# A change to a kernel

A Trainium2 kernel in Tile. Each change is traced through the code before it is run; then its result is given, and at the end why.

## The inputs

From the reference program:

~~~python
D_MODEL = 2048
BATCH = 1
SEQ = 256
DEPTH = 2
CHUNK = 64
N_META = 16
N_A_LAYERS = DEPTH // 2
N_B_LAYERS = DEPTH - N_A_LAYERS
SSD_EXPAND = 2
SSD_D_INNER = SSD_EXPAND * D_MODEL
SSD_HEADDIM = 64
SSD_HEADS = SSD_D_INNER // SSD_HEADDIM
SSD_GROUPS = 8
SSD_HEADS_PER_GROUP = SSD_HEADS // SSD_GROUPS
SSD_STATE = 128
SSD_CONV = 4
SSD_CONV_DIM = SSD_D_INNER + 2 * SSD_GROUPS * SSD_STATE
SSD_IN_DIM = SSD_D_INNER + SSD_CONV_DIM + SSD_HEADS
SB_HEAD_DIM = 128
SB_HEADS = D_MODEL // SB_HEAD_DIM
SB_WIDTH = SB_HEADS * SB_HEAD_DIM
Q_BLOCK = 128
FFN_HIDDEN = -(-8 * D_MODEL // (3 * 256)) * 256
EPS = 1e-6
kernel_name = "yoco_ssd_stickbreaking_hybrid"
_drawn_inputs = setup_inputs
def setup_inputs(seed: int = 0) -> dict:
    key = jax.random.key(seed)
    ks = jax.random.split(key, 24)
    f32 = jnp.float32
    def nrm(k, shape, scale):
        return jax.random.normal(k, shape, f32) * scale
    x = nrm(ks[0], (BATCH, SEQ, D_MODEL), 1.0)
    meta_tokens = nrm(ks[1], (N_META, D_MODEL), 1.0)
    norm_mix = 1.0 + nrm(ks[2], (DEPTH, D_MODEL), 0.02)
    norm_ffn = 1.0 + nrm(ks[3], (DEPTH, D_MODEL), 0.02)
    ssd_in_proj = nrm(ks[4], (N_A_LAYERS, D_MODEL, SSD_IN_DIM), D_MODEL ** -0.5)
    ssd_conv_w = nrm(ks[5], (N_A_LAYERS, SSD_CONV, SSD_CONV_DIM), SSD_CONV ** -0.5)
    ssd_conv_b = nrm(ks[6], (N_A_LAYERS, SSD_CONV_DIM), 0.02)
    dt0 = jnp.exp(jax.random.uniform(ks[7], (N_A_LAYERS, SSD_HEADS), f32,
                                     math.log(1e-3), math.log(1e-1)))
    ssd_dt_bias = dt0 + jnp.log(-jnp.expm1(-dt0))
    ssd_a_log = jnp.log(jax.random.uniform(ks[8], (N_A_LAYERS, SSD_HEADS), f32, 1.0, 16.0))
    ssd_d = 1.0 + nrm(ks[9], (N_A_LAYERS, SSD_HEADS), 0.02)
    ssd_norm = 1.0 + nrm(ks[10], (N_A_LAYERS, SSD_D_INNER), 0.02)
    ssd_out_proj = nrm(ks[11], (N_A_LAYERS, SSD_D_INNER, D_MODEL), SSD_D_INNER ** -0.5)
    kv_norm = 1.0 + nrm(ks[12], (D_MODEL,), 0.02)
    w_kv = nrm(ks[13], (D_MODEL, 2 * SB_WIDTH), D_MODEL ** -0.5)
    sb_w_q = nrm(ks[14], (N_B_LAYERS, D_MODEL, SB_WIDTH), D_MODEL ** -0.5)
    sb_w_o = nrm(ks[15], (N_B_LAYERS, SB_WIDTH, D_MODEL), SB_WIDTH ** -0.5)
    ffn_gate_up = nrm(ks[16], (DEPTH, D_MODEL, 2 * FFN_HIDDEN), D_MODEL ** -0.5)
    ffn_down = nrm(ks[17], (DEPTH, FFN_HIDDEN, D_MODEL), FFN_HIDDEN ** -0.5)
    final_norm = 1.0 + nrm(ks[18], (D_MODEL,), 0.02)
    return {"x": x, "meta_tokens": meta_tokens, "norm_mix": norm_mix, "norm_ffn": norm_ffn,
            "ssd_in_proj": ssd_in_proj, "ssd_conv_w": ssd_conv_w, "ssd_conv_b": ssd_conv_b,
            "ssd_dt_bias": ssd_dt_bias, "ssd_a_log": ssd_a_log, "ssd_d": ssd_d,
            "ssd_norm": ssd_norm, "ssd_out_proj": ssd_out_proj, "kv_norm": kv_norm,
            "w_kv": w_kv, "sb_w_q": sb_w_q, "sb_w_o": sb_w_o, "ffn_gate_up": ffn_gate_up,
            "ffn_down": ffn_down, "final_norm": final_norm}
def setup_inputs(seed=0):
    import zlib
    import numpy as np
    out = dict(_drawn_inputs(seed))
    spreads = {}
    factors = {'norm_ffn': 3.654,
     'ssd_d': 4.469,
     'ssd_norm': 3.376,
     'kv_norm': 19.421,
     'final_norm': 8.083}
    for name, (base, spread) in spreads.items():
        noise = np.random.default_rng([zlib.crc32(name.encode()), seed]).standard_normal(out[name].shape)
        drawn = base * np.exp(spread * noise) if base else spread * noise
        out[name] = __import__('jax').numpy.asarray(drawn.astype(out[name].dtype))
    for name, factor in factors.items():
        out[name] = (out[name] * factor).astype(out[name].dtype)
    return out
~~~

## The kernel

This version passes the check below. Parts that the changes do not touch are left out, as marked.

~~~python
from contextlib import ExitStack
import concourse.bass as bass
import concourse.tile as tile
from concourse import mybir
F32 = mybir.dt.float32
F32R = mybir.dt.float32r
AF = mybir.ActivationFunctionType
ALU = mybir.AluOpType
PSUM = bass.MemoryType.PSUM
DRAM = bass.MemoryType.DRAM
P = 128
D = 2048
KD = D // P
SEQ = 256
META = 16
T = SEQ + META
G = 8
HPG = 8
HD = 64
NH = G * HPG
DI = 4096
GT = DI // G // P
FF = 5632
KF = FF // P
CONV = 4
EPS = 1e-6
WC = 8
LC = 8
BLK = [(0, 128), (128, 256), (256, 272)]
QRY = [(0, 128), (128, 272)]
OQ = 128
SCALE = 128 ** -0.5
NEG = -1e30
FILLERS = 4
WAKE = 10
TP = 320
PARTS = [(0, 24), (24, KF)]
PAD = {"u": 0, "uq": 64, "y": 0, "ob": 0, "hid": 0, "sa": 16}
RUNS = [(0, 5), (5, 11), (11, 16), (16, 22)]
SLOTS = [35, 48]
BC = 256
NG = D // (2 * BC)
SHIFT = 48
RAW = 5
TT = 3
START = 1
BEGIN = 2
LAG = 3
KEEP = 0.6
LQ = 2
PIECES = [(k, 1) for k in range(4)] + [(k, 2) for k in range(4, KD, 2)]
def trunk(tc, a, out):
    nc = tc.nc
    V, S, PE = nc.vector, nc.scalar, nc.tensor
    pin = tc.keep_in_program_order
    with tc.tile_pool(name="const", bufs=1) as cp, \
            tc.tile_pool(name="wt", bufs=1) as wp, \
            tc.tile_pool(name="st", bufs=2) as sp, \
            tc.tile_pool(name="dram", bufs=1, space=DRAM) as dp, \
            tc.tile_pool(name="pp", bufs=4, space=PSUM) as pp, \
            tc.tile_pool(name="pr", bufs=1, space=PSUM) as prp:
        uctx = ExitStack()
        upool = uctx.enter_context(tc.tile_pool(name="up", bufs=1, side="right"))
        h = cp.tile([P, KD, T], F32, name="h")
        cp.tile([P, 24], F32, name="room")
        gam = cp.tile([P, 5, KD], F32, name="gam")
# ... lines 67 to 69 left out
        cw = upool.tile([P, CONV + 1, 48], F32, name="cw")
        gd = upool.tile([P, 2, 32], F32, name="gd")
        hd = upool.tile([NH, 2], F32, name="hd")
        ones = cp.tile([P, P], F32, name="ones")
        V.memset(ones, 1.0)
        oner = cp.tile([P, P], F32R, name="oner")
        V.tensor_copy(oner, ones)
        epst = cp.tile([P, 1], F32, name="epst")
        V.memset(epst, EPS)
        warm = cp.tile([P, 1], F32, name="warm")
        S.activation(warm, epst, AF.Identity)
        ident = cp.tile([P, P], F32, name="ident")
# ... lines 82 to 84 left out
        causal = upool.tile([P, T - OQ], F32, name="causal")
# ... lines 86 to 88 left out
        sel = upool.tile([P, P], F32, name="sel")
# ... lines 90 to 93 left out
        def nm(s):
            uid[0] += 1
            return f"{s}_{uid[0]}"
        def load(src, k0, n, m=P):
            raw = wp.tile([P, LC, P], F32, tag="raw", name=nm("raw"), bufs=RAW)
            b0 = k0 // LC * LC
            b1 = min(b0 + LC, src.shape[0] // (P * m))
            piece = src[b0 * P * m:b1 * P * m].rearrange("(p k c) -> p k c", p=P, c=m)
            nc.sync.dma_start(raw[:, :n, :m], piece[:, k0 - b0:k0 - b0 + n, :])
            return raw
        def high():
            return wp.tile([P, WC * P + 64], F32R, tag="hi", name=nm("hi"), bufs=5)
        def low():
            return wp.tile([P, WC * P + 64], F32R, tag="lo", name=nm("lo"), bufs=4)
        def halves(raw, n, m=P):
            hi, lo = [t[:, :WC * P].rearrange("p (k c) -> p k c", c=P) for t in (high(), low())]
            S.copy(hi[:, :n, :m], raw[:, :n, :m])
            V.tensor_tensor(out=lo[:, :n, :m], in0=raw[:, :n, :m],
                            in1=hi[:, :n, :m].bitcast(F32), op=ALU.subtract)
            return hi, lo
        def pair(pool, K, n, pad, step, tail=0, **kw):
            t = pool.tile([P, pad + 2 * K * step + tail], F32R, **kw)
            t = t[:, pad:pad + 2 * K * step].rearrange("p (s k t) -> p s k t", s=2, t=step)
            return [t[:, i, :, :n] for i in range(2)]
        def mac(ps, hi, lo, j, x, k, first, last, m=P):
            n = x[0].shape[-1]
            wh, wl, xh, xl = hi[:, j, :m], lo[:, j, :m], x[0][:, k, :], x[1][:, k, :]
            PE.matmul(ps[:, :n], wh, xl, start=first, stop=False)
            PE.matmul(ps[:, :n], wh, xh, start=False, stop=False)
            PE.matmul(ps[:, :n], wl, xh, start=False, stop=last)
        def beat(hi, lo, x):
            b = prp.tile([P, 512], F32, tag="pr", name=nm("beat"))
            for w, s in ((hi, 0), (hi, 1), (lo, 0)):
                PE.matmul(b[:, :P], w[:, 0, :], x[s][:, 0, :P], start=True, stop=True)
        def project(src, x, m=P, o=None, then=None, beats=False):
            K = x[0].shape[1]
            if o is None:
                o = pp.tile([P, 512], F32, tag="pp", name=nm("pp"))
# ... lines 132 to 144 left out
        def project_block(srcs, x, then=None):
            K = x[0].shape[1]
            pss = [pp.tile([P, 512], F32, tag="pp", name=nm("pp")) for _ in srcs]
            for k0 in range(0, K, WC):
                c = min(WC, K - k0)
                for ps, src in zip(pss, srcs):
                    hi, lo = halves(load(src, k0, c), c)
                    for j in range(c):
                        mac(ps, hi, lo, j, x, k0 + j, k0 + j == 0, k0 + j == K - 1)
                    pump()
                if k0 == 0 and then:
                    then()
            return pss
        def times(dst, ps, r):
            V.tensor_tensor(out=dst, in0=ps[:, :r.shape[-1]], in1=r, op=ALU.mult)
        def residual(hm, ps):
            V.tensor_tensor(out=hm, in0=ps[:, :hm.shape[-1]], in1=hm, op=ALU.add)
        def split_scaled(dst, k, src, gcol):
            S.activation(dst[0][:, k, :], src, AF.Identity, scale=gcol)
            V.scalar_tensor_tensor(out=dst[1][:, k, :], in0=src, scalar=gcol,
                                   in1=dst[0][:, k, :].bitcast(F32),
                                   op0=ALU.mult, op1=ALU.subtract)
        def sumsq(acc, src, first):
            n = src.shape[-1]
            if first:
                S.activation(acc, src, AF.Square)
            else:
                sq = sp.tile([P, T], F32, tag="sq", name=nm("sq"))
                S.activation(sq[:, :n], src, AF.Square)
                V.tensor_tensor(out=acc, in0=acc, in1=sq[:, :n], op=ALU.add)
        def rstd(dst, acc, width, whole=True):
            n = acc.shape[-1]
            ps = prp.tile([P, 512], F32, tag="pr", name=nm("pr"))
            if whole:
                PE.matmul(ps[:, :n], ones, acc, start=True, stop=True)
            else:
                hl = [sp.tile([P, T], F32R, tag="sq", name=nm("hl"))[:, :n] for _ in range(2)]
                S.copy(hl[0], acc)
                V.tensor_tensor(out=hl[1], in0=acc, in1=hl[0].bitcast(F32), op=ALU.subtract)
                for i in range(2):
                    PE.matmul(ps[:, :n], oner, hl[i], start=i == 0, stop=i == 1)
            sd = sp.tile([P, T], F32, tag="ms", name=nm("sd"), bufs=1)[:, :n]
            S.activation(sd, ps[:, :n], AF.Sqrt, bias=epst, scale=1.0 / width)
            V.reciprocal(dst, sd)
        side = []
        def pump(steps=1):
            while side and steps:
                if next(side[0], True):
                    side.pop(0)
                steps -= 1
        rB = cp.tile([P, T], F32, name="rB")
        acc = cp.tile([P, T], F32, name="acc")
        u = pair(upool, KD, T, PAD["u"], TP, 24, tag="u", name="u0")
        first = [pp.tile([P, 512], F32, tag="pp", name=nm("pp")) for _ in range(GT)]
        wake = prp.tile([P, 512], F32, tag="pr", name="wake")
        for i in range(WAKE):
            PE.matmul(wake[:, :P], ones, ones, start=True, stop=True)
        def piece_h(k, c):
            if k > 1:
                nc.sync.dma_start(h[:, k:k + c, :], a["hT"][:, k:k + c, :])
        def piece_w(k, c):
            raw = wp.tile([P, LC, P], F32, tag="raw", name=nm("raw"), bufs=RAW)
            piece = a["w_first"][k * GT * P * P:(k + c) * GT * P * P]
            nc.sync.dma_start(raw[:, :GT * c], piece.rearrange("(p m c) -> p m c", p=P, c=P))
            return raw
        def split_piece(k, c):
            for i in range(k, k + c):
                split_scaled(u, i, h[:, i, :], gam[:, 0, i:i + 1])
        def mac_piece(k, c, raw):
            hi, lo = halves(raw, GT * c)
            for m in range(GT):
                for i in range(c):
                    mac(first[m], hi, lo, c * m + i, u, k + i, k + i == 0, k + i == KD - 1)
        def square_piece(k, c):
            for i in range(k, k + c):
                sumsq(acc, h[:, i, :], i == 0)
        AHEAD = 7
# ... lines 222 to 238 left out
        with tc.tile_pool(name="ssd0", bufs=1) as q0, \
                tc.tile_pool(name="ptr", bufs=1, space=PSUM) as ptp, \
                tc.tile_pool(name="py", bufs=2, space=PSUM) as pyp, \
                ExitStack() as ctx:
            xins = []
            for i in range(4):
                xi = q0.tile([P, T + CONV - 1], F32, name=f"xin{i}")
                V.memset(xi[:, :CONV - 1], 0.0)
                xins.append(xi)
            cumD = dp.tile([NH, T], F32, name="cumD")
            cumT = q0.tile([P, 2, NH], F32, name="cumT")
            dtT = q0.tile([P, 2, NH], F32, name="dtT")
            R = GT * META
            cumR = q0.tile([P, NH], F32, name="cumR")
            dtR = q0.tile([P, NH], F32, name="dtR")
            own = q0.tile([P, GT, META], F32, name="own")
# ... lines 255 to 258 left out
            wT = q0.tile([P, NH], F32, name="wT")
            q0.tile([P, 32], F32, name="gap")
            ybuf = [pair(q0, 2 * GT, T, PAD["y"], TP, name=f"y{i}") for i in range(2)]
            with tc.tile_pool(name="dtp", bufs=1) as dq:
                psd = ptp.tile([P, 512], F32, tag="pt", name=nm("pt"))[:, :T]
# ... lines 264 to 277 left out
                def ahead(ct):
                    early[ct] = project(a["w_in"][32 + ct], u, o=pyp.tile([P, 512], F32, tag="py", name=nm("pe")))
                ahead(32)
                v = dq.tile([NH, T], F32, name="v")
# ... lines 282 to 285 left out
                e = dq.tile([NH, T], F32, name="e")
                S.activation(e, v, AF.Abs)
                S.activation(e, e, AF.Exp, scale=-1.0)
                den = dq.tile([NH, T], F32, name="den")
# ... lines 290 to 292 left out
                s2 = dq.tile([NH, T], F32, name="s2")
# ... lines 294 to 302 left out
                dt = dq.tile([NH, T], F32, name="dt")
                V.scalar_tensor_tensor(out=dt, in0=den, scalar=2.0, in1=v,
                                       op0=ALU.mult, op1=ALU.add)
                na = dq.tile([NH, 1], F32, name="na")
                S.activation(na, hd[:, 1:2], AF.Exp)
                da = dq.tile([NH, T], F32, name="da")
                V.tensor_scalar(da, dt, na, -1.0, ALU.mult, ALU.mult)
                cum = dq.tile([NH, T], F32, name="cum")
                one = dq.tile([NH, T - OQ], F32, name="one")
# ... lines 312 to 317 left out
                rep = dq.tile([NH, 2, GT, META], F32, name="rep")
                pt = ptp.tile([P, 512], F32, tag="pt", name=nm("pt"))
# ... lines 320 to 329 left out
                pl = prp.tile([P, 512], F32, tag="pr", name=nm("pl"))
# ... lines 331 to 334 left out
            q1 = ctx.enter_context(tc.tile_pool(name="ssd1", bufs=1))
            q2 = ctx.enter_context(tc.tile_pool(name="ssd2", bufs=2))
            cnt = [0]
            silus = []
            xlast = q1.tile([P, P], F32, name="xlast")
            elast = [q1.tile([P, GT, 2, META], F32, name=f"elast{i}") for i in range(2)]
            for z in (xlast, *elast):
                nc.gpsimd.memset(z, 0.0)
            def conv_tile(ct, dst, ready=None):
# ... lines 344 to 348 left out
                ca = q2.tile([P, T], F32, tag="ca", name=nm("ca"))
# ... lines 350 to 355 left out
            def ssd_project(g):
                xc = q2.tile([P, GT, T], F32, tag="xc", name=nm("xc"))
                bc = q2.tile([P, 2, T], F32, tag="bc", name=nm("bc"))
                zs = q2.tile([P, GT, T], F32, tag="zs", name=nm("zs"))
                def gate_tile(j):
                    zt = q2.tile([P, T], F32, tag="zt", name=nm("zt"))
                    times(zt, gates0.pop(0) if gates0 else project(a["w_in"][GT * g + j], u), rB)
                    silus.append(S.activation(zs[:, j, :], zt, AF.Silu))
                    pump()
# ... lines 365 to 378 left out
            def head_bcast(t, n, g):
                return t[:n, HPG * g:HPG * (g + 1)].unsqueeze(2).to_broadcast([n, HPG, HD])
            def ssd_scan(g, bc, xc, zs):
                gh = slice(HPG * g, HPG * (g + 1))
                xd, gm = [None] * 2, [None] * 2
                def transposed(b, pool, tag):
                    b0, b1 = BLK[b]
                    pt = pool.tile([P, 512], F32, tag=tag, name=nm("pt"))
                    for j in range(GT):
                        PE.transpose(pt[:, j * P:(j + 1) * P], xc[:, j, b0:b1], ident)
                    return pt.rearrange("p (h d) -> p h d", d=HD)
                def scaled(ph, t, tag):
                    x = q1.tile([P, HPG, HD], F32, tag=tag, name=nm("x"))
                    V.tensor_tensor(out=x, in0=ph, in1=head_bcast(t, P, g), op=ALU.mult)
                    return x
                def load_decay(b):
                    c0, c1 = QRY[b]
                    et = q2.tile([P, HPG, c1 - c0], F32, tag="et", name=nm("et"))
                    nc.sync.dma_start(et, cumD[gh, c0:c1].partition_broadcast(P))
                    gm[b] = et
                def fall(b):
                    for i in range(HPG):
                        c = HPG * g + i
                        S.activation(gm[b][:, i, :], gm[b][:, i, :], AF.Relu, scale=-1.0, bias=cumT[:, b, c:c + 1])
                def mix(b):
                    V.tensor_tensor(out=gm[b], in0=gm[b],
                                    in1=cbd[b].unsqueeze(1).to_broadcast(list(gm[b].shape)), op=ALU.mult)
                def rows_bcast(t):
                    return t[:R, gh].unsqueeze(2).to_broadcast([R, HPG, META])
# ... lines 408 to 412 left out
                ef = q2.tile([P, GT, T - OQ], F32, tag="ef", name=nm("ef"), bufs=1)
# ... lines 414 to 416 left out
                ke = q2.tile([P, P // META, META], F32, tag="ke", name=nm("ke"), bufs=1)
                S.copy(ke, bc[:, 0, 256:].unsqueeze(1).to_broadcast([P, P // META, META]))
                xe = q2.tile([P, GT, META], F32, tag="xe", name=nm("xe"), bufs=1)
                S.copy(xe, xc[:, :, 256:])
                pc = pyp.tile([P, 512], F32, tag="py", name=nm("pc"))
# ... lines 422 to 425 left out
                pl = prp.tile([P, 512], F32, tag="pr", name=nm("pt"))
                PE.transpose(pl[:R, :P], xe.rearrange("p j t -> p (j t)"), ident)
                cb = q2.tile([P, 416], F32, tag="cb", name=nm("cb"), bufs=1)
                V.tensor_tensor(out=cb[:, 0:128], in0=pc[:, 0:128], in1=causal[:, :128], op=ALU.mult)
                V.tensor_tensor(out=cb[:, 272:416], in0=pc[:, 272:416], in1=causal, op=ALU.mult)
                cl = q2.tile([P, GT, META], F32, tag="cl", name=nm("cl"), bufs=1)[:R]
# ... lines 432 to 457 left out
                ga = upool.tile([P, T], F32, tag="ga", name=nm("ga"))
                pys = [pool.tile([P, 512], F32, tag=tag, name=nm("py"))
# ... lines 460 to 474 left out
                for j in (2, 3, 0, 1):
                    py, c = pys[j], GT * g + j
                    yt = q2.tile([P, T], F32, tag="yt", name=nm("yt"))
# ... lines 478 to 485 left out
                rg = upool.tile([P, T], F32, tag="rg", name=nm("rg"))
# ... lines 487 to 496 left out
            def out_project(g0, u_next):
                last = u_next is not None
                def finish(m, ps):
                    residual(h[:, m, :], ps)
                    if last:
                        split_scaled(u_next, m, h[:, m, :], gam[:, 2, m:m + 1])
                        sumsq(acc, h[:, m, :], m == 0)
                for m in range(KD):
                    src = a["w_out"][m, GT * g0 * P * P:GT * (g0 + 2) * P * P]
                    finish(m, project(src, ybuf[g0 // 2 % 2]))
                    if m > 1 and (m % 2 or g0 == 4):
                        pump()
# ... lines 509 to 515 left out
            out_project(6, u)
        def tile_pair(gu, m, u, pre, then=None, beats=False):
            return pre.pop(0) if pre else project(gu[m], u, then=then, beats=beats)
        def ffn0(u, finish):
            with tc.tile_pool(name="ffn0", bufs=1) as fp, \
                    tc.tile_pool(name="fft0", bufs=2) as ft:
                gu, dn = a["w_gu"][0], a["w_down"]
                pre = project_block([gu[0], gu[KF], gu[1], gu[KF + 1]], u, lambda: rstd(rB, acc, D))
                for f0, f1 in PARTS:
                    hid = pair(fp, PARTS[0][1], T, PAD["hid"], TP, tag="hid", name=nm("hid0"))
                    hid = [v[:, :f1 - f0] for v in hid]
                    for m in range(f0, f1):
                        gt = ft.tile([P, T], F32, tag="gt", name=nm("gt"))
                        times(gt, tile_pair(gu, m, u, pre), rB)
                        S.activation(gt, gt, AF.Silu)
                        ut = ft.tile([P, T], F32, tag="ut", name=nm("ut"))
# ... lines 532 to 543 left out
        def finish0(m, ps):
            if m == 0:
                ukv[0] = pair(upool, KD, T, PAD["u"], TP, 24, tag="u", name="ukv")
            residual(h[:, m, :], ps)
            split_scaled(ukv[0], m, h[:, m, :], gam[:, 4, m:m + 1])
            sumsq(acc, h[:, m, :], m == 0)
# ... lines 550 to 552 left out
        vpool = vctx.enter_context(tc.tile_pool(name="vp", bufs=1))
        with tc.tile_pool(name="att1", bufs=1) as b1p, \
                tc.tile_pool(name="att2", bufs=2) as b2p, \
                tc.tile_pool(name="psa", bufs=3, space=PSUM) as pap:
# ... lines 557 to 561 left out
            W = L0 + L1
            mask = b1p.tile([P, W], F32, name="mask")
# ... lines 564 to 567 left out
            reset = b1p.tile([P, W], F32, name="reset")
            nc.gpsimd.memset(reset, 0.0)
            nc.gpsimd.memset(reset[:, L0 - 1:L0], 1.0)
            SET = 4
            own = b1p.tile([P, 2 * SET, META], F32, name="own")
# ... lines 573 to 577 left out
            sss = [b1p.tile([P, SET, 2, META], F32, name=f"ss{i}") for i in range(2)]
            for z in sss:
                nc.gpsimd.memset(z, 0.0)
            def shared(tag, w=META):
                return b2p.tile([P, SET, 2, w], F32, tag=tag, name=nm(tag))
            def flat(t):
                return t.rearrange("p h b k -> p (h b k)")
            def attend(m, kT, qT, vT, vs, ss, pk):
                i = m % SET
                S.copy(vs[:, i], vT.rearrange("p (b k) -> p b k", k=P)[:, 1:, :META])
                psc = pap.tile([P, 512], F32, tag="at", name=nm("psc"))
                PE.matmul(psc[:, :L0], qT[:, 0:128], kT[:, :L0], start=True, stop=True)
                PE.matmul(psc[:, L0:W], qT[:, 128:256], kT, start=True, stop=True)
                sc = b2p.tile([P, 2, T], F32, tag="sc", name=nm("sc"))
# ... lines 592 to 594 left out
                kp = b2p.tile([P, W], F32, tag="kp", name=nm("kp"))
                S.activation(kp, sc, AF.Sigmoid, scale=-SCALE)
                S.activation(sc, sc, AF.Sigmoid, scale=SCALE)
                tl = b2p.tile([P, 2, T], F32, tag="tl", name=nm("tl"), bufs=1)
# ... lines 599 to 606 left out
                pt = prp.tile([P, 512], F32, tag="pr", name=nm("pt"))
                for b in range(2):
                    pin(PE.transpose(pt[:, b * P:(b + 1) * P], vT[:, b * P:(b + 1) * P], ident))
                vb = b2p.tile([P, 2 * P], F32, tag="vb", name=nm("vb"))
                pb = pap.tile([P, 512], F32, tag="at", name=nm("pb"))
                for b, c in enumerate((0, L0, L0 + P)):
                    pin(PE.transpose(pb[:, b * P:(b + 1) * P], sc[:, c:c + P], ident))
                ab = b2p.tile([P, 3 * P], F32, tag="ab", name=nm("ab"))
# ... lines 615 to 619 left out
                if i == SET - 1:
                    vsT = b1p.tile([P, P], F32, tag="vsT", name=nm("vsT"))
                    S.copy(vsT, pt[:, 256:384])
                    bd = b1p.tile([P, 2 * SET, META], F32, tag="bd", name=nm("bd"))
# ... lines 624 to 626 left out
                po = pap.tile([P, 512], F32, tag="at", name=nm("po"))
# ... lines 628 to 642 left out
            def key(m):
                kT = b2p.tile([P, T], F32, tag="kT", name=nm("kT"))
                times(kT, pre.pop(0) if pre else project(a["w_kv"][m], ukv), rB)
                return kT
            def value(m):
                vT = b2p.tile([P, 3 * P], F32, tag="vT", name=nm("vT"), bufs=3)
                times(vT[:, :T], pre.pop(0) if pre else project(a["w_kv"][KD + m], ukv), rB)
                return vT
            def query(m):
                qT = b2p.tile([P, SEQ], F32, tag="qT", name=nm("qT"))
                times(qT, project(a["w_q"][m], uq), rB[:, META:])
                return qT
            def others(m):
                for k in (m - 3, m - 1, m - 2):
                    if 0 <= k < len(heads):
                        next(heads[k], None)
# ... lines 659 to 670 left out
            def rest():
                yield
                others(KD + 1)
                yield
                others(KD + 2)
            side.append(rest())
            u = pair(vpool, KD, SEQ, PAD["uq"], SEQ, tag="v", name="u2")
            def finish_o(m, ps):
                hm = h[:, m, META:]
                residual(hm, ps)
                split_scaled(u, m, hm, gam[:, 3, m:m + 1])
                sumsq(acc[:, META:], hm, m == 0)
# ... lines 683 to 687 left out
        with tc.tile_pool(name="ffn1", bufs=1) as fp, \
                tc.tile_pool(name="fft1", bufs=2) as ft, \
                tc.tile_pool(name="psx", bufs=1, space=PSUM) as pxp:
            gu, dn = a["w_gu"][1], a["w_dn"]
            fp.tile([P, PAD["sa"]], F32, name="shift")
            r = rB[:, META:]
            res = [h[:, 4 * g:4 * g + 4, :].rearrange("p k t -> p (k t)")[:, :4 * BC].rearrange("p (b c) -> p b c", c=BC)
                   for g in range(NG)]
            ss = cp.tile([P, 2, NG], F32, name="ss")
            rt = cp.tile([P, 2], F32, name="rt")
            def bank(i):
                if i == 3:
                    return prp.tile([P, 512], F32, tag="pr", name=nm("x3")).rearrange("p (b c) -> p b c", c=BC)
                return pxp.tile([P, 512], F32, tag=f"x{i}", name=nm("x")).rearrange("p (b c) -> p b c", c=BC)
            def quarter():
                return fp.tile([P, 4, BC], F32, tag="tt", name=nm("tt"), bufs=TT)
            def short(ps):
                for i in (1, 0):
                    pin(PE.matmul(ps, u[0][:, 0, PAD["sa"]:PAD["sa"] + P], u[i][:, 0, :P], start=True, stop=True,
                                  skip_group_check=True))
            def turn(gs, roots):
                banks = []
                for g in gs:
                    for b in range(2):
                        ps = bank(2 * (g % 2) + b)
                        for i in range(4):
                            pin(PE.transpose(ps[:, i // 2, i % 2 * P:(i % 2 + 1) * P],
                                             h[:, 4 * g + i, META + b * P:META + (b + 1) * P], ident))
                        banks.append((g, b, ps))
                rp = pp.tile([P, 512], F32, tag="pp", name=nm("rp"))
                if roots:
                    for b in range(2):
                        pin(PE.transpose(rp[:, b * P:(b + 1) * P], r[:, b * P:(b + 1) * P], ident))
                    V.tensor_copy(rt, rp[:, :2 * P:P])
                short(rp[:, 2 * P:3 * P])
                for g, b, ps in banks:
                    S.copy(res[g][:, 2 * b:2 * b + 2], ps)
            slots = {}
            def slot(part):
                if part not in slots:
                    t = fp.tile([P, 2 * SLOTS[part % 2] * P], F32R, tag=f"sa{part % 2}", name=nm("sa"))
                    t = t.rearrange("p (s b t) -> p s b t", s=2, t=P)
                    slots[part] = [t[:, 0], t[:, 1]]
                return slots[part]
            def where(j):
                part = [i for i, (a0, a1) in enumerate(RUNS) if a0 <= j < a1][0]
                w = 8 if part == len(RUNS) - 1 else 7
                return part, w, (j - RUNS[part][0]) * w
            def keep(j, up):
                part, w, at = where(j)
                hi, lo = slot(part)
                n = w - 4
                V_ = up[:, 4 - n:]
                S.copy(hi[:, at:at + n], V_)
                sm = ft.tile([P, 4, P], F32, tag="sm", name=nm("sm"), bufs=1)
                V.tensor_tensor(out=sm[:, 0], in0=up[:, 0], in1=up[:, 3], op=ALU.add)
                V.tensor_tensor(out=sm[:, 2], in0=up[:, 0], in1=up[:, 1], op=ALU.subtract)
                V.tensor_tensor(out=sm[:, 1], in0=sm[:, 0], in1=up[:, 1], op=ALU.subtract)
                V.tensor_tensor(out=sm[:, 3], in0=up[:, 2], in1=sm[:, 1], op=ALU.subtract)
                V.tensor_tensor(out=lo[:, at:at + n], in0=V_, in1=hi[:, at:at + n].bitcast(F32), op=ALU.subtract)
                S.copy(hi[:, at + n:at + w], sm)
                V.tensor_tensor(out=lo[:, at + n:at + w], in0=sm, in1=hi[:, at + n:at + w].bitcast(F32), op=ALU.subtract)
            def blocks(t):
                return t[:, SHIFT:SHIFT + 4 * BC].rearrange("p (b c) -> p b c", c=BC)
            def split(src, n, own=False):
                lo = fp.tile([P, 3 * BC + 64], F32R, tag="lq", name=nm("lq"), bufs=LQ) if own else low()
                lo = lo[:, SHIFT:SHIFT + n * BC].rearrange("p (b c) -> p b c", c=BC)
                hi = blocks(high())
                S.copy(hi[:, :n], src[:, :n])
                return hi, lo
            def less(src, w, n):
                V.tensor_tensor(out=w[1][:, :n], in0=src[:, :n], in1=w[0][:, :n].bitcast(F32), op=ALU.subtract)
            def three(ps, st, b, w, c, first, last):
                for x, y, f, l in ((0, 1, first, False), (0, 0, False, False), (1, 0, False, last)):
                    PE.matmul(ps, st[x][:, b], w[y][:, c], start=f, stop=l, skip_group_check=True)
            def fetch(g, j):
                raw = wp.tile([P, LC, P], F32, tag="raw", name=nm("raw"), bufs=RAW)
                nc.sync.dma_start(raw, dn[g, j].rearrange("(p k c) -> p k c", p=P, c=P))
                return raw.rearrange("p (b k) c -> p b (k c)", b=4)
            def quad(xs, g, j, first, last):
                _, w, at = where(j)
                st = slot(where(j)[0])
                at += w - 7
                raw = fetch(g, j)
                t = quarter()
                w1 = split(raw, 3, True)
                V.tensor_tensor(out=t[:, 0:2], in0=raw[:, 3:4].to_broadcast([P, 2, BC]), in1=raw[:, 0:2], op=ALU.subtract)
                V.tensor_tensor(out=t[:, 2], in0=raw[:, 1], in1=t[:, 0], op=ALU.subtract)
                V.tensor_tensor(out=t[:, 3], in0=raw[:, 2], in1=t[:, 2], op=ALU.subtract)
                less(raw, w1, 3)
                w2 = split(t, 4)
                less(t, w2, 4)
                if first and g == 0:
                    short(xs[3][:, 1, :P])
                for ps, b, w, c, f in ((xs[3][:, 0], 0, w1, 0, True), (xs[0][:, 0], 1, w1, 2, True),
                                       (xs[2][:, 0], 6, w1, 1, True), (xs[2][:, 1], 2, w2, 3, False),
                                       (xs[1][:, 0], 3, w2, 0, True), (xs[0][:, 1], 4, w2, 2, False),
                                       (xs[1][:, 1], 5, w2, 1, False)):
                    three(ps, st, at + b, w, c, first and f, last)
            def whole(g, j):
                raw = fetch(g, j)
                w1 = split(raw, 4)
                less(raw, w1, 4)
                return w1
            def products(cs, j, w1, t, c, first, last):
                _, w, at = where(j)
                st = slot(where(j)[0])
                b1, b2 = ((1, 2), (0, 3))[t]
                c1, c2 = ((0, 2), (3, 1))[c]
                three(cs[t][:, c], st, at + b1, w1, c1, first and c == 0, False)
                three(cs[t][:, c], st, at + b2, w1, c2, False, last)
            def plain(cs, g, j, first, last):
                w1 = whole(g, j)
                for t in range(2):
                    for c in range(2):
                        products(cs, j, w1, t, c, first, last)
            def gather(xs, g):
                e, f = quarter(), quarter()
                S.copy(f[:, 3], xs[3][:, 0])
                V.tensor_tensor(out=f[:, 0], in0=xs[0][:, 1], in1=f[:, 3], op=ALU.add)
                V.tensor_tensor(out=e[:, 0], in0=xs[0][:, 0], in1=f[:, 3], op=ALU.add)
                V.tensor_tensor(out=f[:, 1:3], in0=xs[1], in1=f[:, 0:1].to_broadcast([P, 2, BC]), op=ALU.add)
                V.tensor_tensor(out=e[:, 3], in0=xs[1][:, 0], in1=f[:, 2], op=ALU.add)
                V.tensor_tensor(out=e[:, 1:3], in0=xs[2], in1=f[:, 1:3], op=ALU.add)
                for t in range(2):
                    c = slice(2 * t, 2 * t + 2)
                    V.scalar_tensor_tensor(out=res[g][:, c], in0=e[:, c], scalar=rt[:, t:t + 1], in1=res[g][:, c],
                                           op0=ALU.mult, op1=ALU.add)
            def collect(cs, g, t):
                c = slice(2 * t, 2 * t + 2)
                V.scalar_tensor_tensor(out=res[g][:, c], in0=cs[t], scalar=rt[:, t:t + 1], in1=res[g][:, c],
                                       op0=ALU.mult, op1=ALU.add)
            def weight(g):
                gf = ft.tile([P, 4, P], F32, tag="up", name=nm("gf"), bufs=1).rearrange("p k c -> p (k c)")
                nc.sync.dma_start(gf, a["gfin"][2 * BC * g:2 * BC * (g + 1)].partition_broadcast(P))
                return gf
            def flat(g, t):
                return res[g].rearrange("p b c -> p (b c)")[:, 2 * BC * t:2 * BC * (t + 1)]
            def square(g, t):
                junk = quarter().rearrange("p b c -> p (b c)")[:, :2 * BC]
                S.activation(junk, flat(g, t), AF.Square, accum_out=ss[:, t, g:g + 1])
            def weigh(g, t, gf):
                V.tensor_tensor(out=flat(g, t), in0=flat(g, t), in1=gf, op=ALU.mult)
            def run(part, g):
                j0, j1 = RUNS[part]
                x = [bank(i) for i in range(4)]
                for j in range(j0, j1):
                    quad(x, g, j, j == j0, j == j1 - 1)
                    if j == j1 - 1:
                        gather(x, g)
                    yield j
            work = [(p, g) for p in range(len(RUNS) - 1) for g in range(NG)]
            total = sum(RUNS[p][1] - RUNS[p][0] for p, g in work)
            going, due, spent, ready = [None, 0], [0.0], [0], [0]
            def step():
                if going[0] is None:
                    if not work:
                        return False
                    p, g = work[0]
                    going[0], going[1] = run(p, g), RUNS[p][0]
                if going[1] >= ready[0] or made[going[1]] + LAG > ticks[0] and not ended:
                    return False
                p, g = work[0]
                next(going[0])
                going[1] += 1
                spent[0] += 1
                if going[1] == RUNS[p][1]:
                    going[0] = None
                    work.pop(0)
                    due[0] -= 1.0
                return True
            ticks, made, ended = [0], [], []
            def tick():
                ticks[0] += 1
                i = ticks[0]
                if i in (3, 5):
                    turn((0, 1) if i == 3 else (2, 3), i == 3)
                if i > BEGIN:
                    left = total - spent[0] + len(work) + KEEP * (KF // 2 - len(made))
                    due[0] = min(due[0] + left / max(4 * KF - 8 - i, 4), 1.2)
                if due[0] >= 0.99 and step():
                    due[0] -= 1
            pre = project_block([gu[0], gu[KF], gu[1], gu[KF + 1]], u, lambda: rstd(r, acc[:, META:], D))
            ticks[0] = 0
            for m in range(KF):
                gt = ft.tile([P, SEQ], F32, tag="gt", name=nm("gt"), bufs=1)
                fresh = not pre
                times(gt, tile_pair(gu, m, u, pre, tick, beats=m == 2), r)
                S.activation(gt, gt, AF.Silu)
                if fresh:
                    tick()
                if m % 2 == 0:
                    up = ft.tile([P, 4, P], F32, tag="up", name=nm("up"), bufs=1)
                ut = tile_pair(gu, KF + m, u, pre, tick)
                dst = up[:, 2:4] if m % 2 else up[:, 1::-1]
                V.tensor_tensor(out=dst, in0=ut[:, :SEQ].rearrange("p (b t) -> p b t", b=2),
                                in1=gt.rearrange("p (b t) -> p b t", b=2), op=ALU.mult)
                if m % 2:
                    keep(m // 2, up)
                    due[0] -= KEEP
                if fresh:
                    tick()
                if m % 2:
                    ready[0] = m // 2 + 1
                    made.append(ticks[0])
            ended.append(True)
            while step():
                pass
            j0, j1 = RUNS[-1]
            def pbank():
                return [pp.tile([P, 512], F32, tag="pp", name=nm("pp")).rearrange("p (b c) -> p b c", c=BC) for _ in range(2)]
            def done(g, cs=None):
                gf = weight(g)
                for t in range(2):
                    if cs:
                        collect(cs, g, t)
                    square(g, t)
                    weigh(g, t, gf)
            sd = cp.tile([P, 2, 2], F32, name="sd")
            def scale(g, t, eng):
                y = flat(g, t)
                if eng is S:
                    S.activation(y, y, AF.Identity, scale=sd[:, t, 1:2])
                else:
                    V.tensor_scalar(y, y, sd[:, t, 1:2], None, ALU.mult)
                nc.sync.dma_start(out[:, t, 2 * BC * g:2 * BC * (g + 1)], y)
            def root(t):
                V.tensor_reduce(out=sd[:, t, 0:1], in_=ss[:, t], axis=mybir.AxisListType.X, op=ALU.add)
                S.activation(sd[:, t, 1:2], sd[:, t, 0:1], AF.Sqrt, bias=epst, scale=1.0 / D)
                V.reciprocal(sd[:, t, 1:2], sd[:, t, 1:2])
            def feed(make, g):
                cs = make()
                for j in range(j0, j1):
                    if g:
                        plain(cs, g, j, j == j0, j == j1 - 1)
                    else:
                        quad(cs, g, j, j == j0, j == j1 - 1)
                    yield cs
            f0, f1, f2 = feed(lambda: [bank(i) for i in range(4)], 0), feed(pbank, 1), feed(pbank, 2)
            for f in (f1, f1, f0, f1, f0, f1, f0, f1, f0, f1, f0):
                x = next(f)
                if f is f1:
                    c1 = x
            c2 = next(f2)
            x = next(f0)
            next(f2)
            done(1, c1)
            next(f2)
            gather(x, 0)
            next(f2)
            done(0)
            for _ in f2:
                pass
            c3 = pbank()
            for j in range(j0, j1 - 4):
                plain(c3, 3, j, j == j0, False)
            held = [(j, whole(3, j)) for j in range(j1 - 4, j1)]
            for t in range(2):
                for c in range(2):
                    for j, w1 in held:
                        products(c3, j, w1, t, c, False, j == j1 - 1)
                    if t == 0 and c == 0:
                        done(2, c2)
                if t == 0:
                    gf = weight(3)
                    S.activation(warm, ss[:, 1, 2:3], AF.Sqrt)
                    collect(c3, 3, 0)
                    square(3, 0)
                    weigh(3, 0, gf)
                    root(0)
                    for g, e in ((0, V), (1, S), (2, V), (3, S)):
                        scale(g, 0, e)
            collect(c3, 3, 1)
            square(3, 1)
            weigh(3, 1, gf)
            root(1)
            for g, e in ((0, V), (1, S), (2, V), (3, V)):
                scale(g, 1, e)
        vctx.close()
def tiled(np, w, width=P):
    k, m = w.shape
    t = w.reshape(k // P, P, m // width, width).transpose(2, 1, 0, 3)
    runs = [t[:, :, b:b + LC].reshape(m // width, -1) for b in range(0, k // P, LC)]
    return np.concatenate(runs, axis=1)
def quads(np, w):
    t = w.reshape(KF // 2, 2, P, NG, 2, BC).transpose(3, 0, 2, 1, 4, 5)
    t = np.stack([t[:, :, :, 0, 0], t[:, :, :, 1, 1], t[:, :, :, 1, 0], t[:, :, :, 0, 1]], axis=3)
    return t.reshape(NG, KF // 2, -1)
def first_pieces(np, w):
    t = w.reshape(KD, P, GT, P).transpose(1, 2, 0, 3)
    return np.concatenate([t[:, :, k:k + c].reshape(-1) for k, c in PIECES])
def columns(np, v):
    return v.reshape(-1, P).T
# ... lines 981 to 1008 left out
def build(shapes):
    import concourse.bacc as bacc
    nc = bacc.Bacc("TRN2", target_bir_lowering=False, num_devices=1, dynamic_dma_scratch_size=1024)
    a = {n: nc.dram_tensor(n, s, F32, kind="ExternalInput").ap() for n, s in shapes.items()}
    out = nc.dram_tensor("out", (P, 2, D), F32, kind="ExternalOutput").ap()
    with tile.TileContext(nc) as tc:
        trunk(tc, a, out)
    return nc
def kernel(**inputs):
    import numpy as np
    from concourse.bass_utils import run_bass_kernel_spmd
    arrays = arrange(inputs)
    nc = build({n: v.shape for n, v in arrays.items()})
    r = run_bass_kernel_spmd(nc, [arrays], core_ids=[0])
    got = r.results[0]["out"]
    return np.ascontiguousarray(got.transpose(1, 0, 2).reshape(SEQ, D))[None]
~~~

## The check

Each version is built for the chip and then run in the instruction-level simulator with its race detector on. The run must end, and the outputs must be finite and agree with the reference within bounds. A version can fail by a data race, a semaphore race, a deadlock, NaN or inf, wrong values, a read of memory that it has not written, or a refusal by the build. The simulator fills memory that was never written with NaN and refuses most reads of bytes that still belong to an earlier tile. Tile gives a tile its slot at its first write; tiles of one tag take their slots in the order in which the code first writes them, while other ready work may be reordered; a deadlock over slots is found when the kernel is built. The race detector takes semaphore waits and drains, with what follows from them, as order. Queue order serves between TensorE's matmuls and transposes, except in the row-tile case below; on another engine it does not order a compute instruction's write after an earlier compute instruction's read, whatever the distance. It also counts as data races, when nothing orders them, two engines on one PSUM bank and 32-partition quadrant, reads included; two matmuls from different row tiles of one tiling mode into one bank and quadrant; and two Pool instructions in which different Q7 cores both read or both write the same 16 partitions, the cores being counted from each operand's start partition. A wait on an engine's compute instruction covers its earlier compute instructions. Most reads of SBUF or PSUM bytes last written under another tensor's name are refused, padding included.

## Change 1, to the kernel above

~~~diff
--- before.py
+++ after.py
@@ -36,17 +36,18 @@
 TP = 320
 PARTS = [(0, 24), (24, KF)]
 PAD = {"u": 0, "uq": 64, "y": 0, "ob": 0, "hid": 0, "sa": 16}
-RUNS = [(0, 5), (5, 11), (11, 16), (16, 22)]
-SLOTS = [35, 48]
+RUNS = [(0, 5), (5, 11), (11, 17), (17, 22)]
+SLOTS = [42, 42]
 BC = 256
 NG = D // (2 * BC)
 SHIFT = 48
 RAW = 5
 TT = 3
 START = 1
-BEGIN = 2
+BEGIN = 5
 LAG = 3
-KEEP = 0.6
+ROOM = 0.3
+WORK = {"half": 1.27, "unit": 1.1, "gather": 3.7, "keep": 2.0}
 LQ = 2
 PIECES = [(k, 1) for k in range(4)] + [(k, 2) for k in range(4, KD, 2)]
 def trunk(tc, a, out):
@@ -693,7 +694,7 @@
             r = rB[:, META:]
             res = [h[:, 4 * g:4 * g + 4, :].rearrange("p k t -> p (k t)")[:, :4 * BC].rearrange("p (b c) -> p b c", c=BC)
                    for g in range(NG)]
-            ss = cp.tile([P, 2, NG], F32, name="ss")
+            ss = cp.tile([P, 2, NG + 1], F32, name="ss")
             rt = cp.tile([P, 2], F32, name="rt")
             def bank(i):
                 if i == 3:
@@ -813,21 +814,21 @@
                     c = slice(2 * t, 2 * t + 2)
                     V.scalar_tensor_tensor(out=res[g][:, c], in0=e[:, c], scalar=rt[:, t:t + 1], in1=res[g][:, c],
                                            op0=ALU.mult, op1=ALU.add)
-            def collect(cs, g, t):
-                c = slice(2 * t, 2 * t + 2)
-                V.scalar_tensor_tensor(out=res[g][:, c], in0=cs[t], scalar=rt[:, t:t + 1], in1=res[g][:, c],
+            def collect(cs, g, t, b=slice(0, 2)):
+                c = slice(2 * t + b.start, 2 * t + b.stop)
+                V.scalar_tensor_tensor(out=res[g][:, c], in0=cs[t][:, b], scalar=rt[:, t:t + 1], in1=res[g][:, c],
                                        op0=ALU.mult, op1=ALU.add)
             def weight(g):
                 gf = ft.tile([P, 4, P], F32, tag="up", name=nm("gf"), bufs=1).rearrange("p k c -> p (k c)")
                 nc.sync.dma_start(gf, a["gfin"][2 * BC * g:2 * BC * (g + 1)].partition_broadcast(P))
-                return gf
-            def flat(g, t):
-                return res[g].rearrange("p b c -> p (b c)")[:, 2 * BC * t:2 * BC * (t + 1)]
-            def square(g, t):
-                junk = quarter().rearrange("p b c -> p (b c)")[:, :2 * BC]
-                S.activation(junk, flat(g, t), AF.Square, accum_out=ss[:, t, g:g + 1])
-            def weigh(g, t, gf):
-                V.tensor_tensor(out=flat(g, t), in0=flat(g, t), in1=gf, op=ALU.mult)
+                return gf.rearrange("p (b c) -> p b c", c=BC)
+            def square(g, t, b=slice(0, 2)):
+                junk = quarter()[:, b]
+                S.activation(junk, res[g][:, 2 * t + b.start:2 * t + b.stop], AF.Square,
+                             accum_out=ss[:, t, g + b.start:g + b.start + 1])
+            def weigh(g, t, gf, dst=None, b=slice(0, 2)):
+                y = res[g][:, 2 * t + b.start:2 * t + b.stop]
+                V.tensor_tensor(out=y if dst is None else dst[:, b], in0=y, in1=gf[:, b], op=ALU.mult)
             def run(part, g):
                 j0, j1 = RUNS[part]
                 x = [bank(i) for i in range(4)]
@@ -837,36 +838,33 @@
                         gather(x, g)
                     yield j
             work = [(p, g) for p in range(len(RUNS) - 1) for g in range(NG)]
-            total = sum(RUNS[p][1] - RUNS[p][0] for p, g in work)
-            going, due, spent, ready = [None, 0], [0.0], [0], [0]
-            def step():
-                if going[0] is None:
-                    if not work:
-                        return False
-                    p, g = work[0]
-                    going[0], going[1] = run(p, g), RUNS[p][0]
-                if going[1] >= ready[0] or made[going[1]] + LAG > ticks[0] and not ended:
+            going, debt, ticks, made = [None, 0], [0.0], [0], []
+            def step(free=False):
+                if not work:
                     return False
                 p, g = work[0]
+                if going[0] is None:
+                    going[0], going[1] = run(p, g), RUNS[p][0]
+                j, last = going[1], going[1] == RUNS[p][1] - 1
+                if not free and (j >= len(made) or made[j] + LAG > ticks[0] or debt[0] > ROOM
+                                 or last and ticks[0] % 8 not in (3, 4, 5, 6)):
+                    return False
                 next(going[0])
                 going[1] += 1
-                spent[0] += 1
-                if going[1] == RUNS[p][1]:
+                debt[0] += WORK["unit"]
+                if last:
                     going[0] = None
                     work.pop(0)
-                    due[0] -= 1.0
+                    debt[0] += WORK["gather"]
                 return True
-            ticks, made, ended = [0], [], []
             def tick():
                 ticks[0] += 1
                 i = ticks[0]
                 if i in (3, 5):
                     turn((0, 1) if i == 3 else (2, 3), i == 3)
+                debt[0] = max(0.0, debt[0] - WORK["half"])
                 if i > BEGIN:
-                    left = total - spent[0] + len(work) + KEEP * (KF // 2 - len(made))
-                    due[0] = min(due[0] + left / max(4 * KF - 8 - i, 4), 1.2)
-                if due[0] >= 0.99 and step():
-                    due[0] -= 1
+                    step()
             pre = project_block([gu[0], gu[KF], gu[1], gu[KF + 1]], u, lambda: rstd(r, acc[:, META:], D))
             ticks[0] = 0
             for m in range(KF):
@@ -884,14 +882,12 @@
                                 in1=gt.rearrange("p (b t) -> p b t", b=2), op=ALU.mult)
                 if m % 2:
                     keep(m // 2, up)
-                    due[0] -= KEEP
+                    debt[0] += WORK["keep"]
                 if fresh:
                     tick()
                 if m % 2:
-                    ready[0] = m // 2 + 1
                     made.append(ticks[0])
-            ended.append(True)
-            while step():
+            while step(True):
                 pass
             j0, j1 = RUNS[-1]
             def pbank():
@@ -904,16 +900,15 @@
                     square(g, t)
                     weigh(g, t, gf)
             sd = cp.tile([P, 2, 2], F32, name="sd")
-            def scale(g, t, eng):
-                y = flat(g, t)
-                if eng is S:
-                    S.activation(y, y, AF.Identity, scale=sd[:, t, 1:2])
-                else:
-                    V.tensor_scalar(y, y, sd[:, t, 1:2], None, ALU.mult)
-                nc.sync.dma_start(out[:, t, 2 * BC * g:2 * BC * (g + 1)], y)
-            def root(t):
-                V.tensor_reduce(out=sd[:, t, 0:1], in_=ss[:, t], axis=mybir.AxisListType.X, op=ALU.add)
-                S.activation(sd[:, t, 1:2], sd[:, t, 0:1], AF.Sqrt, bias=epst, scale=1.0 / D)
+            def scale(g, t, src=None):
+                y = res[g][:, 2 * t:2 * t + 2] if src is None else src
+                V.tensor_scalar(y, y, sd[:, t, 1:2], None, ALU.mult)
+                nc.sync.dma_start(out[:, t, 2 * BC * g:2 * BC * (g + 1)].rearrange("p (b c) -> p b c", c=BC), y)
+            def first(t, n):
+                V.tensor_reduce(out=sd[:, t, 0:1], in_=ss[:, t, :n], axis=mybir.AxisListType.X, op=ALU.add)
+                V.tensor_scalar(sd[:, t, 0:1], sd[:, t, 0:1], 1.0 / D, EPS, ALU.mult, ALU.add)
+            def root(t, n):
+                S.activation(sd[:, t, 1:2], ss[:, t, n:n + 1], AF.Sqrt, bias=sd[:, t, 0:1], scale=1.0 / D)
                 V.reciprocal(sd[:, t, 1:2], sd[:, t, 1:2])
             def feed(make, g):
                 cs = make()
@@ -924,13 +919,14 @@
                         quad(cs, g, j, j == j0, j == j1 - 1)
                     yield cs
             f0, f1, f2 = feed(lambda: [bank(i) for i in range(4)], 0), feed(pbank, 1), feed(pbank, 2)
-            for f in (f1, f1, f0, f1, f0, f1, f0, f1, f0, f1, f0):
+            for f in (f1, f1, f1, f0, f1, f0, f1, f0):
                 x = next(f)
                 if f is f1:
                     c1 = x
             c2 = next(f2)
+            next(f0)
+            next(f2)
             x = next(f0)
-            next(f2)
             done(1, c1)
             next(f2)
             gather(x, 0)
@@ -942,27 +938,36 @@
             for j in range(j0, j1 - 4):
                 plain(c3, 3, j, j == j0, False)
             held = [(j, whole(3, j)) for j in range(j1 - 4, j1)]
-            for t in range(2):
-                for c in range(2):
-                    for j, w1 in held:
-                        products(c3, j, w1, t, c, False, j == j1 - 1)
-                    if t == 0 and c == 0:
-                        done(2, c2)
-                if t == 0:
-                    gf = weight(3)
-                    S.activation(warm, ss[:, 1, 2:3], AF.Sqrt)
-                    collect(c3, 3, 0)
-                    square(3, 0)
-                    weigh(3, 0, gf)
-                    root(0)
-                    for g, e in ((0, V), (1, S), (2, V), (3, S)):
-                        scale(g, 0, e)
-            collect(c3, 3, 1)
-            square(3, 1)
-            weigh(3, 1, gf)
-            root(1)
-            for g, e in ((0, V), (1, S), (2, V), (3, V)):
-                scale(g, 1, e)
+            def part(t, c):
+                for j, w1 in held:
+                    products(c3, j, w1, t, c, False, j == j1 - 1)
+            part(0, 0)
+            done(2, c2)
+            part(0, 1)
+            gf = weight(3)
+            S.activation(warm, ss[:, 1, 2:3], AF.Sqrt)
+            first(0, 3)
+            collect(c3, 3, 0)
+            square(3, 0)
+            weigh(3, 0, gf)
+            root(0, 3)
+            for g in range(NG):
+                scale(g, 0)
+            left, right = slice(0, 1), slice(1, 2)
+            y = quarter()
+            part(1, 0)
+            collect(c3, 3, 1, left)
+            square(3, 1, left)
+            weigh(3, 1, gf, y, left)
+            first(1, 4)
+            part(1, 1)
+            collect(c3, 3, 1, right)
+            square(3, 1, right)
+            weigh(3, 1, gf, y, right)
+            root(1, 4)
+            for g in range(NG - 1):
+                scale(g, 1)
+            scale(3, 1, y[:, :2])
         vctx.close()
 def tiled(np, w, width=P):
     k, m = w.shape
~~~

### Trace

1. Hunks in order.
 - Constants: `RUNS` becomes 5, 6, 6 and 5 steps; `SLOTS = [42, 42]` resizes tags sa0 and sa1; `BEGIN = 5`; `KEEP` goes, `ROOM` and `WORK` come.
 - `ss` widens to `[P, 2, 5]`.
 - `collect`, `square` and `weigh` take a block slice `b`; `weight` returns `[P, 2, 256]`; `flat` goes.
 - `step` and `tick` use `debt`; `ready`, `ended`, `due`, `spent` and `total` go.
 - `scale` is all V, `root` is split into `first` and `root`.
 - The f0/f1/f2 interleave shrinks.
 - The tail reads bank `c3[1]` in two halves and keeps a quarter `y` (tag tt).

2. Slot indices. `where` gives w = 7 for parts 0 to 2 and 8 for part 3. Part 0 needs 5·7 = 35 blocks in sa0, part 1 6·7 = 42 in sa1, part 2 42 in sa0, part 3 5·8 = 40 in sa1. In the last part j = 21 has at = 32, so `keep` writes 32..39, and `quad` with `at += w - 7` reads 33..39. All fall inside 42.

3. Space in the ffn1 phase, bytes per partition, printed tiles only.
 - wt: 5·4096 + 5·4352 + 4·4352 = 59648.
 - const: h 17408, room 96, gam 320, ones, oner and ident 1536, epst and warm 64, rB and acc 2176, ss 64 after padding, rt and sd 64: 21728.
 - st: 2·1088 + 1088 = 3264. vp: 8256·4 = 33024.
 - ffn1: 64 + 2·43008 + 3·4096 + 2·3328 = 105024. fft1: 1024 + 2048 + 2048 = 5120.
 - Total 227808. The Trainium skill's SBUF page gives 224 KiB = 229376 active; `dynamic_dma_scratch_size=1024` leaves 228352 if that is the whole reserve. Spare is 544, where the old version had 1600 (sa was 84992, ss 32). Left-out lines could hold small const tiles, and any close of `uctx` is among them. It fits on the printed lines, narrowly; ss also adds 32 bytes to const in earlier phases, whose totals cannot be formed.

4. Can `keep` overwrite or wait for a live slot? Part 2 first writes sa0 at keep(11), part 3 first writes sa1 at keep(17). If earlier runs were emitted after those keeps, slots of raw, hi and pp could lock in a circle. The ticks must be run. `pre` serves m = 0 and 1, then four ticks per m (taking `project` to call `then` once; its body is partly left out), so `made[j]` = 8j and keep(j) sits between ticks 8j−1 and 8j.
 - Tick 6: j = 0, debt 1.1. Then j = 1 at 11, 2 at 19, 3 at 27, 4 at 35 (35 % 8 = 3, allowed), debt 4.8.
 - g = 1: tick 39, then after keep(5) 42, 43, 44, 45 (residue 5).
 - g = 2: 51..54; 55 is refused (residue 7), 59 accepts.
 - g = 3: 63, 66, 67, 68, 69 (residue 5). Part 0 ends at tick 69; keep(11) comes after 87. That closes sa0.

5. Part 1: 75..79, and j = 10 at 83 (`made[10]` + 3 = 83). g = 1: 87, 90..94 (residue 6). g = 2: 100..103, 106, 107. g = 3: 111, 114..118. The end at 118 precedes keep(17) after 135. Part 2 starts at 124 and takes j = 16 at 131 = 128 + 3. Leftovers are drained by `while step(True)`, which skips the gate and returns False when `work` is empty. No index beyond `made` is reached.

6. Could a run touch banks or `res` before `turn`? `turn` is called at ticks 3 and 5, and `i > BEGIN` first holds at 6. The pr slot is also taken by `beat`, but only for `beats=m == 2`, ticks 1 to 4. That is closed by the raised `BEGIN`.

7. Names. `def first(t, n)` rebinds trunk's `first`, the list that `mac_piece` closes over. `mac_piece` belongs to the start of the program, and inside `quad`, `plain`, `products` and `three`, `first` is a parameter. `def part(t, c)` meets only locals called `part`. No printed line still uses `flat(g, t)`, `due` or `KEEP`; `done` uses the new signatures with defaults.

8. The interleave. With five steps, the list gives f1 five turns and f0 three. Then f2, f0 (4), f2, f0 (5), so `x` is complete before `gather(x, 0)`, and f1's last step precedes `done(1, c1)`. f2 has 1, 2, 3, 4 and the loop's fifth. No `next` runs past an end. pp holds two for f1 and two for f2; `c3` takes f1's pair after `collect`. For `c3`, `range(17, 18)` is one plain step with start, and 18..21 are held: four hi of 5 and four lo of 4, freed when `part(1, 1)` ends; no later code asks for either tag.

9. Statistics. `square` writes column `g + b.start`: 0, 1, 2, 3 for t = 0; for t = 1 also 4 from the right half. `first(0, 3)` sums 0..2 and forms sum/D + EPS; `root(0, 3)` adds column 3 through Sqrt's scale and bias. `first(1, 4)` follows the left square and sums 0..3; `root(1, 4)` adds column 4. Every read column has a writer, and no column is added twice. The accumulator input is now `[P, 2, 256]` rather than flat; its blocks are adjacent in memory, and the ScalarE tables page says the accumulator adds along the free dim. A bias as a per-partition SBUF operand is allowed by the same page.

10. The split bank. `part(1, 0)` ends with stop on `c3[1][:, 0]`; `collect(c3, 3, 1, left)` reads it on V; `part(1, 1)` then writes `c3[1][:, 1]`, the same bank and quadrants. The PSUM page makes such an overlap a collision, even on disjoint columns. Both go through one tile, and Tile serializes any same-bank pair of two engines within a tensor, so V waits for PE and the later PE writes wait for V. Values: j = 17's start on column block 0 cleared the bank, block 1's first write overwrote and set its bits; `part(1, 1)` has no start, so it adds. The page also allows a synchronised read inside a group. `skip_group_check=True` remains.

11. Quarter `y`. Its slot comes at `weigh(3, 1, gf, y, left)`, after the left junk; the right junk needs another. At most three with TT = 3, and junk is freed after its write. `weigh` left and right fill `y[:, 0:2]`, exactly what `scale(3, 1, y[:, :2])` reads. `gf` of group 3 takes the single "up" slot after done(2) and stays alive until the right weigh with no later claimant. In-place `scale` on V and its DMA are ordered by Tile's dependencies, and the DMA's shapes match.

12. Weighing: the riskiest new access is V's read of half of `c3[1]` before PE resumes on that bank, closed by the same-tile bank tracking of step 10. The slot turnover, the likeliest deadlock, is closed by the tick counts 69 against 87 and 118 against 135. The remaining doubt is the thin space margin of step 3 and unseen const tiles. The forecast is a pass.

Verdict before the run: it passes the check (chance of passing: 83 in 100).

### Result

The version passed the check.

## Why change 1 passed

A near version deadlocked:

~~~text
DeadlockException: Deadlock detected!
Tile x_3001_22780 (needed by I-22781, InstMatmult from kernel.py::715) is waiting for a slot of tag 'x0' of pool 'psx' (bufs=1); all of that tag's slots are held by x_2983_22676.
Tile hi_3033_23010 (needed by I-23011, InstTensorCopy from kernel.py::757) is waiting for a slot of tag 'hi' of pool 'wt' (bufs=5); all of that tag's slots are held by hi_3011_22842, hi_3014_22872, hi_3020_22914, hi_3023_22944, hi_3028_22978.
Tile lo_3029_22979 (needed by I-22981, InstTensorTensor from kernel.py::112) is waiting for a slot of tag 'lo' of pool 'wt' (bufs=4); all of that tag's slots are held by lo_3012_22843, lo_3015_22873, lo_3021_22915, lo_3024_22945.
[cut]
~~~

From that version to this one:

~~~diff
--- before.py
+++ after.py
@@ -45,5 +45,5 @@
 TT = 3
 START = 1
-BEGIN = 2
+BEGIN = 5
 LAG = 3
 ROOM = 0.3
~~~

The tightest place is the start of the down-projection runs. `run` claims four banks with `x = [bank(i) for i in range(4)]`, and `gather` reads them only after the part's last step. `turn((2, 3), ...)` at tick 5 asks for the same single-slot tags, x0 to x2 and pr.

`made[0]` is 0, because `pre` serves m = 0 and 1 without ticks. With `LAG` 3 the first step is allowed from tick 3. By then the 2.0 of debt from keep(0) has fallen through 0.73 to 0, below `ROOM`.

Under `BEGIN = 2` the run therefore starts at tick 3 and holds the banks. Its last step, j = 4, can come no earlier than tick 35. The transposes of tick 5 come before it in the code and wait for x0; `short`, pinned behind them, is the first write of `rp`, so the later pp tiles wait too, and with them the keeps that steps j = 1 to 4 need, and x0 is never released. The message shows this: a tile for an InstMatmult waits for 'x0', held by x_2983_22676. The hi and lo waits are likely the queue behind it.

`BEGIN = 5` with `if i > BEGIN:` moves the first step to tick 6, after both turns. The rule is one slot per tag, from the code and the message.

The starting kernel also had `BEGIN = 2`. There `due` started at -0.6 after keep(0) and reached 0.99 only at tick 5 (about 1.02), where `turn` is called before `step`.

On a chip. No chip run of this version is shown, and a pass in the simulator leaves that open.

The trace in hindsight. Step 6 decided it: the first step can come only at tick 6, after the turns of ticks 3 and 5. It asked about touching banks early and did not spell out the circle of slots that the near version met.

One false detail in step 6: "`beats=m == 2`, ticks 1 to 4". The flag goes only to the gate call, which takes tick 1 as `then` and ends before tick 2; the up call, which takes tick 3 and ends before tick 4, has no beats.

The slot indices, the total of 227808 bytes and the tick counts 69 and 118 recount correctly. The pass settles the space doubt of step 3 for the build. Steps 3 and 4 rested on left-out lines: small tiles, and `project` calling `then` once.

To carry over. When a change reschedules work that holds single-slot PSUM banks until a late gather, find the earliest tick at which it can start and check that every other user of those tags that precedes the gather in the code has already been issued.
